# A change to a kernel

A Trainium2 kernel in raw Bass. Each change is traced through the code before it is run; then its result is given, and at the end why.

## The inputs

From the reference program:

~~~python
D_MODEL = 1024
BATCH = 1
SEQ = 256
DEPTH = 1
CHUNK = 64
EPS = 1e-6
GLA_HEADS = 4
GLA_DK = 128
GLA_DV = 128
GLA_LOWRANK = 16
GLA_TAU = 16.0
GLA_QK = GLA_HEADS * GLA_DK
GLA_V = GLA_HEADS * GLA_DV
SGU_GROUPS = 4
SGU_GROUP_DIM = 128
SGU_BLOCK = 128
SGU_W = SGU_GROUPS * SGU_GROUP_DIM
PEER_HEADS = 8
PEER_DKEY = 256
PEER_NKEYS = 128
PEER_TOPK = 16
PEER_EXPERTS = PEER_NKEYS * PEER_NKEYS
PEER_TOKEN_BLOCK = 128
IN_COLS = (GLA_QK, GLA_QK, GLA_V, GLA_V, GLA_LOWRANK, SGU_W, SGU_W, D_MODEL, D_MODEL)
IN_WIDTH = sum(IN_COLS)
ATTN_HEADS = 8
ATTN_QK_DIM = 32
ATTN_V_DIM = 2 * ATTN_QK_DIM
ATTN_WIDTH = ATTN_HEADS * ATTN_V_DIM
Q_BLOCK = 128
SSM_HEADS = 16
SSM_HEAD_DIM = 64
SSM_WIDTH = SSM_HEADS * SSM_HEAD_DIM
SSM_GROUPS = 2
SSM_HEADS_PER_GROUP = SSM_HEADS // SSM_GROUPS
SSM_STATE = 128
CONV_WIDTH = 4
CHUNK_2 = 128
MIX_WIDTH = ATTN_WIDTH + SSM_WIDTH
D_FF = 2816
Q_COLS = ATTN_HEADS * 2 * ATTN_QK_DIM
K_COLS = ATTN_HEADS * 2 * ATTN_QK_DIM
def setup_inputs(seed=0):
    out = dict(first_inputs(seed))
    for name, value in second_inputs(seed + 1).items():
        if name != "x":
            out[name + "_2"] = value
    return out
def setup_inputs(seed=0):
    import zlib
    import numpy as np
    out = dict(_drawn_inputs(seed))
    spreads = {}
    factors = {'gla_norm_g': 7.925,
     'sgu_ln_g': 11.824,
     'sgu_ln_b': 11.82,
     'sgu_b': 8.311,
     'lambda_q1_2': 8.0,
     'lambda_k1_2': 6.248,
     'lambda_k2_2': 45.925,
     'attn_subln_g_2': 3.068,
     'conv_b_2': 3.429,
     'ffn2_post_g_2': 3.571,
     'norm2_g': 2.829}
    for name, (base, spread) in spreads.items():
        noise = np.random.default_rng([zlib.crc32(name.encode()), seed]).standard_normal(out[name].shape)
        drawn = base * np.exp(spread * noise) if base else spread * noise
        out[name] = __import__('jax').numpy.asarray(drawn.astype(out[name].dtype))
    for name, factor in factors.items():
        out[name] = (out[name] * factor).astype(out[name].dtype)
    return out
~~~

## The kernel

This version passes the check below. Parts that the changes do not touch are left out, as marked.

~~~python
import math
from contextlib import ExitStack
import concourse.bass as bass
from concourse import mybir
P = 128
T, D = 256, 1024
NT, NK = T // P, D // P
RING = 3
PART = 1024
ITEM = 2 * PART
NBUF = 3
EPS = 1e-6
GLA_H, GLA_TAU, CH = 4, 16.0, 64
LOWR = 16
PEER_H, TOPK, NKEYS = 8, 16, 128
NEG = -3.0e38
FF = 2816
NF = FF // P
AT_H, AT_D, AT_V = 8, 32, 64
LAMBDA_INIT = 0.8 - 0.6 * math.exp(0.0)
SSM_H, SSM_G, SSM_P = 16, 2, 64
XC = 12
CONVW = 4
# ... lines 24 to 30 left out
FFI = 3 * NF // 2
# ... lines 32 to 34 left out
ITEMS = FFB0 + FFI
S_WQ, S_EXP = 40, 56
S_FFA = S_EXP + 2 * P
S_MIX = S_FFA + 3 * NF
S_FFB = S_MIX + 32
S_END = S_FFB + 3 * NF
COLS = {}
# ... lines 42 to 46 left out
NCOLS = _at
PART_END = {}
MAIN, USE_PART = [], {}
_parts, _counted = 0, 0
def _part(main=None, other=None):
    global _parts, _counted
    if main is None and other is None:
        _counted += 1
        PART_END[_parts] = ("part_used", _counted)
    else:
        PART_END[_parts] = other or ("main", main)
    _parts += 1
def _use(*names_who):
    for name, who in names_who:
        USE_PART[name] = _parts - 1
        MAIN.append((name, who))
def _by_feature(a, b, wa, wb):
    _part(), _part(main=a), _use((a, wa)), _part(), _part(main=b), _use((b, wb))
def _by_token(a, b, who):
    _part(), _part(), _part(), _part(main=b), _use((a, who), (b, who))
# ... lines 67 to 96 left out
def _feed_forward(base, last):
    _part(), _part(other=("gu_done", base + 1))
    for f in range(NF - 1):
        _part(), _part(other=("gu_done", base + f + 2)), _part(other=("fa_used", (NF - 1) * (base > 0) + f + 1))
    _part(main=last + "3")
    _use(*[(f"{last}{i}", "dve") for i in range(4)])
assert _parts == S_FFA
FFA_COUNT = _counted
# ... lines 105 to 117 left out
FFB_COUNT = _counted
_feed_forward(NF, "fb")
assert _parts == S_END
MAIN_AT = {name: i for i, (name, _) in enumerate(MAIN)}
T_PART = {"n1": -1, "ya": S_WQ - 1, "yb": S_WQ - 1, "mg": S_WQ - 1, "n2": S_WQ, "idx": S_EXP - 1,
          "ffa": S_FFA - 1, "mix": S_MIX - 1, "xs": S_FFB - 1, "bm": S_FFB - 1, "pt": S_FFB - 1, "att": S_FFB - 1,
          "ssm": S_FFB - 1, "ffb": S_FFB}
TSTAGES = [("n1", 4), ("ya", 2), ("yb", 2), ("mg", 4), ("n2", 4), ("idx", 2), ("ffa", 4), ("mix", 4),
           ("xs", 4), ("bm", 1), ("pt", 6), ("att", 2), ("ssm", 4), ("ffb", 4)]
T_AT, _n = {}, 0
for _name, _k in TSTAGES:
    T_AT[_name] = _n
    _n += _k
def reads_upto(i, who):
    return sum(1 for _, e in MAIN[:i + 1] if e == who)
def program(nc, x, panels1, experts, ffa, panels2, ffb, cols, w_low, w_gate_up, w_sgu, k12, w_dt,
# ... lines 134 to 136 left out
    ALU = mybir.AluOpType
    ACT = mybir.ActivationFunctionType
    AX = mybir.AxisListType.X
# ... lines 140 to 142 left out
    with ctx:
        def sb(name, shape, dt=f32):
            return ctx.enter_context(nc.sbuf_tensor(name, shape, dt))
        def sem(name):
            return ctx.enter_context(nc.semaphore(name))
        raw = sb("raw", [P, RING, ITEM])
        whi = sb("whi", [P, NBUF, PART], f32r)
        wlo = sb("wlo", [P, NBUF, PART], bf16)
        arena = sb("arena", [P, P * T])
        X = sb("X", [P, NT, D])
# ... lines 153 to 157 left out
        i1T, i2T, gT = sel[:, 0], sel[:, 1], sel[:, 2]
        ident = sb("ident", [P, P])
        iota = sb("iota", [P, P])
        C = sb("C", [P, NCOLS])
        nst = sb("nst", [P, 2, 10])
        hst = sb("hst", [P, 2, 2, 16])
        ps = ctx.enter_context(nc.psum_tensor("ps", [P, 8, 512], f32))
        def col(name, k=0):
            a, n = COLS[name]
            assert k < n
            return C[:, a + k:a + k + 1]
        class Cut:
            def __init__(self, at=0):
                self.at = at
            def __call__(self, *dims):
                n = math.prod(dims)
                v = arena[:, self.at:self.at + n]
                self.at += n
                assert self.at <= P * T, self.at
                if len(dims) == 2:
                    v = v.rearrange("p (a b) -> p a b", a=dims[0])
                if len(dims) == 3:
                    v = v.rearrange("p (a b c) -> p a b c", a=dims[0], b=dims[1])
                return v
        cut = Cut()
        XN = cut(NT, D)
        Kk, V, R, SU, SV = (cut(NT, 512) for _ in range(5))
        GA, GB = cut(NT, D), cut(NT, D)
        L, ZA, O, OSQ = (cut(NT, 512) for _ in range(4))
        ST = cut(4, GLA_H, P)
        QT = cut(4, T)
        LNG, LNB = cut(512), cut(512)
        WS = cut(4, P)
        YAT, YBT = cut(4, T), cut(4, T)
        MT = cut(NK, T)
        QP = cut(16, T)
        MDEC, WG, ALR = cut(P), cut(512), cut(T)
        C2 = cut(2)
        KS = cut(2, P)
        WL = cut(NK, LOWR)
        DEC = cut(16)
        BNS, MV = cut(NT, 6), cut(NT, 2)
        cut = Cut()
        SC = cut(16, NT, P)
        CAND = cut(NT, PEER_H, 256)
        OH = cut(P, TOPK)
        VAL = cut(NT, 16, TOPK)
        IDF = cut(NT, 16, TOPK)
        BEST = cut(NT, P)
        GS = cut(NT, P)
        IA, IB = cut(NT, P), cut(NT, P)
        I1S, I2S = cut(NT, P), cut(NT, P)
        IDX = cut(NT, 16, TOPK).bitcast(u32)
        CI = cut(NT, P).bitcast(u32)
        CIA = cut(NT, P).bitcast(u32)
        PST = cut(NT, PEER_H)
        G = arena[:, :].rearrange("p (c t) -> p c t", c=P)
        cut = Cut()
        XN2 = cut(NT, D)
        XRAW = cut(XC, T + CONVW - 1)
        XBC = cut(XC, T)
        Z = cut(NT, D)
        AQ, AK = cut(4, T), cut(4, T)
        AV = cut(NT, 512)
        XS, XD = cut(NT, D), cut(NT, D)
        PR = cut(4, 4, 384)
        AOUT = cut(NT, 512)
        YOFF = cut(D)
        BM = cut(2, P)
        CB = cut(4, P)
        MLE, MGT = cut(P), cut(P)
        DB = cut(384)
        WD = cut(NK, SSM_H)
        DT, DU, AD = cut(NT, SSM_H), cut(NT, SSM_H), cut(NT, SSM_H)
        ECUM = cut(3, SSM_H)
        SMALL = cut(3, SSM_H)
        LAM = cut(4, AT_D)
        LS = cut(8)
        AMAX, ASUM = cut(16, 2), cut(16, 2)
        PG = cut(D)
        SSTATE = cut(2, 512)
        TA0 = cut(SSM_H, P)
        prf = PR.rearrange("p a b c -> p (a b c)")
        AT = Cut(2048)(24, P)
        at_aout = 2048 + XC * (T + CONVW - 1) + XC * T + 2048 + 2048 + 1024 + 4096 + 6144
        TA = [TA0, Cut(at_aout)(SSM_H, P)]
        W = [XN2.rearrange("p a b -> p (a b)").rearrange("p (h s) -> p h s", h=SSM_H),
             prf[:, 0:2048].rearrange("p (h s) -> p h s", h=SSM_H)]
        XDS = prf[:, 2048:3072]
        ASQ = prf[:, 3072:4096].rearrange("p (t n) -> p t n", t=NT)
        SSQ = prf[:, 4096:6144].rearrange("p (t n) -> p t n", t=NT)
        MIXA = AQ
        MIXS = XBC[:, 0:8, :]
        HID, HAf = sel[:, 0:2], sel[:, 2]
        FG = XBC.rearrange("p c t -> p (c t)")[:, 0:D]
        ones_slot = (EXP0 + 2) % RING
        ONE1 = raw[:, ones_slot, 0:PART].rearrange("p (b j c) -> p b j c", b=2, j=4)
        ONE2 = raw[:, ones_slot, PART:ITEM].rearrange("p (b j c) -> p b j c", b=2, j=4)
        slot_ready = [sem(f"slot_ready{s}") for s in range(RING)]
        part_hi, part_lo, part_used = sem("part_hi"), sem("part_lo"), sem("part_used")
        raw_used, xt_hi, xt_lo, xt_b = sem("raw_used"), sem("xt_hi"), sem("xt_lo"), sem("xt_b")
# ... lines 259 to 271 left out
        ya_ready, vn_ready, yb_ready, merged, masked = (sem("ya_ready"), sem("vn_ready"), sem("yb_ready"),
                                                        sem("merged"), sem("masked"))
        top_shift, top_exp, sel_ready = sem("top_shift"), sem("top_exp"), sem("sel_ready")
        one_ready, gate_mm, gate_out = sem("one_ready"), sem("gate_mm"), sem("gate_out")
        h_done, gelu_done, a_ready, a_used = sem("h_done"), sem("gelu_done"), sem("a_ready"), sem("a_used")
        gu_done, silu_done, fa_ready, fa_used = sem("gu_done"), sem("silu_done"), sem("fa_ready"), sem("fa_used")
        dt_abs, dt_ln, ad_ready = sem("dt_abs"), sem("dt_ln"), sem("ad_ready")
# ... lines 279 to 284 left out
        def bank(name):
            return ps[:, MAIN_AT[name] % 4]
        def claim(pe, name):
            i = MAIN_AT[name] - 4
            if i >= 0:
                who = MAIN[i][1]
                pe.wait_ge(main_read[who], reads_upto(i, who))
        def read_out(eng, name):
            i = MAIN_AT[name]
            who = MAIN[i][1]
            eng.wait_ge(main_read[who], reads_upto(i, who))
        def arrived(eng, name):
            eng.wait_ge(main_done, MAIN_AT[name] + 1)
            return bank(name)
        def t_bank(stage, j):
            return ps[:, 6 + (T_AT[stage] + j) % 2]
        def t_claim(pe, stage, j):
            i = T_AT[stage] + j - 2
            if i >= 0:
                t_read_wait(pe, i)
        STREAMS = ["n1", "n2", "ffa", "mix", "ffb"]
        def t_read_wait(eng, i):
            for stage, pairs in TSTAGES:
                j = i - T_AT[stage]
                if 0 <= j < pairs:
                    if stage in STREAMS:
                        eng.wait_ge(xt_lo, 4 * STREAMS.index(stage) + j + 1)
                    else:
                        before = sum(1 for s2, n2 in TSTAGES if s2 not in STREAMS for k in range(n2)
                                     if T_AT[s2] + k <= i and (T_AT[s2] + k) % 2 == i % 2)
                        eng.wait_ge(t_read[i % 2], before)
        def t_read_all(eng, stage, pairs):
            last = T_AT[stage] + pairs - 1
            for i in ((last, last - 1) if pairs > 1 else (last,)):
                t_read_wait(eng, i)
        def t_mine(who, stage, pairs):
            return [j for j in range(pairs) if (T_AT[stage] + j) % 2 == who]
        def item_of(p):
            return p // 2 if p < S_WQ else p // 2 + 8 if p < S_FFB else p // 2 + 14
        def half(item, h):
            return raw[:, item % RING, PART * h:PART * h + PART]
        def wait_part_used(eng, p):
            kind, n = PART_END[p]
            if kind == "main":
                eng.wait_ge(main_done, MAIN_AT[n] + 1)
            else:
                eng.wait_ge({"part_used": part_used, "h_done": h_done, "a_used": a_used, "gu_done": gu_done,
                             "fa_used": fa_used}[kind], n)
        def round_part(act, p):
            act.wait_ge(slot_ready[item_of(p) % RING], 16 * (item_of(p) // RING + 1))
            if p >= NBUF:
                wait_part_used(act, p - NBUF)
            act.activation(whi[:, p % NBUF, :], half(item_of(p), p % 2), ACT.Copy).then_inc(part_hi, 1)
        def rest_part(dve, p):
            dve.wait_ge(part_hi, p + 1)
            dve.tensor_tensor(wlo[:, p % NBUF, :], half(item_of(p), p % 2), whi[:, p % NBUF, :].bitcast(f32),
                              ALU.subtract).then_inc(part_lo, 1)
        block = ctx.enter_context(nc.Block())
        @block.sync
        def _(sp):
            sp.dma_start(X[:, :, :], x.rearrange("a (n p) d -> p (a n) d", p=P)).then_inc(x_in, 16)
            def wait_item_used(item):
                if RAW1 <= item < WQ0:
                    j = item - RAW1
                    if j % 2 == 0:
                        sp.wait_ge(raw_used, j // 2 + 1)
                    else:
                        sp.wait_ge(main_done, MAIN_AT[("pa3", "pb3", "ho1", "ho3")[j // 2]] + 1)
                elif RAW2 <= item < FFB0:
                    j = item - RAW2
                    if j < 5:
                        sp.wait_ge(raw_used, 4 + j + 1)
                    else:
                        sp.wait_ge(main_done, MAIN_AT["wm3"] + 1)
                else:
                    p = 2 * (item if item < RAW1 else item - 8 if item < RAW2 else item - 14) + 1
                    sp.wait_ge(part_lo, p + 1)
            def load(item, src):
                if item >= RING:
                    wait_item_used(item - RING)
                sp.dma_start(raw[:, item % RING, :], src).then_inc(slot_ready[item % RING], 16)
            for j in range(EXP0):
                load(j, panels1[j])
            def stream(item0, count, src, split0):
                for j in range(RING):
                    if item0 + j == EXP0 + 2:
                        sp.wait_ge(gate_mm, T // 4)
                    load(item0 + j, src[j])
                turns = (count - RING) // RING
                with sp.Fori(0, turns, 1) as i:
                    for s in range(RING):
                        sp.wait_ge(part_lo, i * (2 * RING) + (split0 + 2 * s + 2))
                        sp.dma_start(raw[:, (item0 + s) % RING, :], src[i * RING + (RING + s)])\
                          .then_inc(slot_ready[(item0 + s) % RING], 16)
                for j in range(RING * (turns + 1), count):
                    load(item0 + j, src[j])
            stream(EXP0, P, experts, S_EXP)
            sp.dma_start(FG, row_post[0:1, :].broadcast_to([P, D])).then_inc(final_in, 16)
            stream(FFA0, FFI, ffa, S_FFA)
            for j in range(FFB0 - MIX0):
                load(MIX0 + j, panels2[j])
            stream(FFB0, FFI, ffb, S_FFB)
            sp.wait_ge(x_new, 6)
            sp.dma_start(out.rearrange("a (n p) d -> p (a n) d", p=P), X[:, :, :]).then_inc(out_done, 16)
            sp.wait_ge(out_done, 16)
        @block.gpsimd
        def _(pool):
# ... lines 392 to 409 left out
            def stream_b(n):
                for j in range(4):
                    pool.wait_ge(xt_hi, 4 * n + j + 1)
                    pool.tensor_copy(XTb[:, 2 * j:2 * j + 2, :], XTh[:, 2 * j:2 * j + 2, :].bitcast(f32))\
                        .then_inc(xt_b, 1)
# ... lines 415 to 417 left out
                                   base=CH - 1, pattern=[[0, CH]], channel_multiplier=-1).then_inc(masked, 1)
            stream_b(0)
            stream_b(1)
            pool.wait_ge(x_new, 2)
            pool.memset(MLE, 1.0).then_inc(pool_const2, 1)
            pool.memset(MGT, 1.0).then_inc(pool_const2, 1)
            pool.memset(XRAW[:, :, 0:CONVW - 1], 0.0).then_inc(pool_const2, 1)
# ... lines 425 to 456 left out
            read_out(pool, "cum")
            pool.wait_ge(t_done, T_AT["pt"] + 6)
            pool.tensor_tensor(XDS.rearrange("p (h n) -> p h n", h=SSM_H),
                               XD[:, 0, :].rearrange("p (h n) -> p h n", h=SSM_H),
# ... lines 461 to 464 left out
        def _(pe):
            def transposes(stage, srcs):
                for j in range((len(srcs) + 3) // 4):
                    t_claim(pe, stage, j)
                    for q, s in enumerate(srcs[4 * j:4 * j + 4]):
                        last = pe.transpose(t_bank(stage, j)[:, P * q:P * q + P], s, ident[:, :])
                    last.then_inc(t_done, 1)
            def tiles(src, n):
                return [src[:, tt, P * k:P * k + P] for k in range(n) for tt in range(NT)]
            def products(out, stationary, moving, w_moving, start, stop):
                (xh, xl, xb), (wh, wl) = (stationary, moving) if w_moving else (moving, stationary)
                for n, (w, x) in enumerate(((wh, xh), (wh, xl), (wl, xb))):
                    last = pe.matmul(out, x if w_moving else w, w if w_moving else x, start=start and n == 0,
                                     stop=stop and n == 2)
                return last
            def u_part(out, p):
                wh = whi[:, p % NBUF].rearrange("p (k e) -> p k e", k=NK)
                wl = wlo[:, p % NBUF].rearrange("p (k e) -> p k e", k=NK)
                for k in range(NK):
                    last = products(out, (wh[:, k], wl[:, k]), (XTh[:, k], XTl[:, k], XTb[:, k]), False,
                                    k == 0, k == NK - 1)
                return last
            def v_part(outs, p, b, start, stop):
                last = []
                for tt in range(NT):
                    t = slice(P * tt, P * tt + P)
                    for hf in range(2):
                        c = slice(512 * hf, 512 * hf + 512)
                        last.append(products(outs[2 * tt + hf], (HAh[:, b, t], HAl[:, b, t], HAb[:, b, t]),
                                             (whi[:, p % NBUF, c], wlo[:, p % NBUF, c]), True, start, stop))
                return last
# ... lines 496 to 511 left out
            def by_feature(names, p):
                for c in range(2 * len(names)):
                    if c % 2 == 0:
                        claim(pe, names[c // 2])
                    pe.wait_ge(part_lo, p + c + 1)
                    u_part(bank(names[c // 2])[:, T * (c % 2):T * (c % 2) + T], p + c)\
                        .then_inc(main_done if c % 2 else part_used, 1)
# ... lines 519 to 539 left out
            def xt_ready(n):
                pe.wait_ge(xt_lo, 4 * n)
                pe.wait_ge(xt_b, 4 * n)
# ... lines 543 to 633 left out
            pe.wait_ge(sel_ready, 1)
            transposes("idx", [s[:, tt, :] for s in (I1S, I2S, GS) for tt in range(NT)])
            def gate_products(b):
                for j in range(4):
                    last = pe.matmul(ps[:, 4 + b, P * j:P * j + P], ONE1[:, b, j, :], ONE2[:, b, j, :], start=True,
                                     stop=True)
                last.then_inc(gate_mm, 1)
            for g in range(2):
                pe.wait_ge(one_ready, g + 1)
                gate_products(g)
            with pe.Fori(1, T // 8, 1) as pair:
                g = pair * 2
                for b in range(2):
                    pe.wait_ge(one_ready, g + (b + 1))
                    pe.wait_ge(gate_out, g + (b - 1))
                    gate_products(b)
            pe.wait_ge(gate_out, T // 4)
            exps = [bank(f"ex{i}") for i in range(4)]
            def hidden(p, b):
                u_part(ps[:, 4 + b, 0:T], p).then_inc(h_done, 1)
            def expert(n, u, b, start=False, wait_bank=True):
                pe.wait_ge(part_lo, n * 2 + (S_EXP + 3))
                pe.wait_ge(gelu_done, n + 1)
                hidden(u, b)
                output(n, u + 1, n * 2 + (S_EXP + 4), b, start)
            def output(n, p, lo, b, start=False, stop=False):
                pe.wait_ge(part_lo, lo)
                pe.wait_ge(a_ready, n + 1)
                last = v_part(exps, p, b, start, stop)
                if stop:
                    for ins in last:
                        ins.then_inc(main_done, 1)
                else:
                    last[-1].then_inc(a_used, 1)
            for i in range(4):
                claim(pe, f"ex{i}")
            for b in range(2):
                pe.wait_ge(part_lo, S_EXP + b + 1)
                hidden(S_EXP + b, b)
            UN = 2 * NBUF
# ... lines 674 to 680 left out
            def feed_forward(s0, base, outs):
                fb = base
                def gate_up(f, p, lo, b, wait_bank=True):
                    pe.wait_ge(part_lo, lo)
                    if wait_bank:
                        pe.wait_ge(fa_ready, f + (fb - 1))
                    u_part(ps[:, 4 + b, 0:T], p).then_inc(part_used, 1)
                    pe.wait_ge(part_lo, lo + 1)
                    u_part(ps[:, 4 + b, T:2 * T], p + 1).then_inc(gu_done, 1)
                def down(f, p, lo, b, start=False, stop=False):
                    pe.wait_ge(part_lo, lo)
                    pe.wait_ge(fa_ready, f + (fb + 1))
                    last = v_part([bank(name) for name in outs], p, b, start, stop)
                    if stop:
                        for ins in last:
                            ins.then_inc(main_done, 1)
                    else:
                        last[-1].then_inc(fa_used, 1)
# ... lines 699 to 701 left out
                def chunk(f, s, start=False):
                    gate_up(f + 1, s0 + 2 + 3 * s, f * 3 + (s0 + 3), (s + 1) % 2, wait_bank=not start)
                    down(f, s0 + 4 + 3 * s, f * 3 + (s0 + 5), s % 2, start=start)
# ... lines 705 to 758 left out
            def between_tokens(c):
                pe.wait_ge(ta_ready, c + 1)
                for q in range(4):
                    claim(pe, f"ss{4 * c + q}")
                    for j in range(4):
                        last = pe.matmul(bank(f"ss{4 * c + q}")[:, P * j:P * j + P], TA[c][:, 4 * q + j, :], MLE,
                                         start=True, stop=True)
                    last.then_inc(main_done, 1)
# ... lines 767 to 815 left out
        def _(act):
            steps = [0]
            parts = [0]
            def split_to(p):
                for q in range(parts[0], p + 1):
                    round_part(act, q)
                parts[0] = max(parts[0], p + 1)
            def limit(p):
                for end in (S_WQ, S_FFB, S_END):
                    if p < end:
                        return min(p + 2, end - 1)
            def take(name):
                split_to(limit(USE_PART[name]))
                act.wait_ge(main_done, MAIN_AT[name] + 1)
                return bank(name)
            def after(name):
                split_to(limit(USE_PART[name]))
                read_out(act, name)
            def turned_pair(stage, j):
                split_to(limit(T_PART[stage]))
                act.wait_ge(t_done, T_AT[stage] + j + 1)
            def link(ins):
                steps[0] += 1
                ins.then_inc(act_step, 1)
                act.wait_ge(act_step, steps[0])
            def read_done(ins):
                ins.then_inc(main_read["act"], 1)
            def norm_stats(i, parts):
                for n, part in enumerate(parts):
                    w = part.shape[-1]
                    last = act.activation(XN.rearrange("p t d -> p (t d)")[:, w * n:w * n + w], part, ACT.Square,
                                          accum_out=nst[:, i % 2, n:n + 1])
                last.then_inc(norm_sq, 1)
                act.wait_ge(norm_ms, i + 1)
                act.activation(nst[:, i % 2, 6:8], nst[:, i % 2, 4:6], ACT.Sqrt).then_inc(norm_sd, 1)
            def head_root(i, n):
                act.wait_ge(head_ms, i + 1)
                act.activation(hst[:, i % 2, 1, 0:n], hst[:, i % 2, 0, 0:n], ACT.Sqrt).then_inc(head_sd, 1)
            def turned(stage, pairs, dst, gain=None):
                for j in t_mine(1, stage, pairs):
                    turned_pair(stage, j)
                    for q in range(2):
                        k = 2 * j + q
                        last = act.activation(dst[:, k, :], t_bank(stage, j)[:, T * q:T * q + T], ACT.Copy,
                                              scale=1.0 if gain is None else gain(k))
                    last.then_inc(t_read[1], 1)
            def stream_hi(stage, gain):
                for j in range(4):
                    turned_pair(stage, j)
                    for q in range(2):
                        k = 2 * j + q
                        last = act.activation(XTh[:, k, :], t_bank(stage, j)[:, T * q:T * q + T], ACT.Copy,
                                              scale=col(gain, k))
                    last.then_inc(xt_hi, 1)
# ... lines 870 to 915 left out
                if h:
                    b = take(f"sc{h - 1}")
                    read_done(act.activation(SC[:, 2 * h - 2:2 * h].rearrange("p a t k -> p (a t k)"), b, ACT.Copy))
            act.wait_ge(top_shift, 1)
            act.activation(GS, GS, ACT.Exp).then_inc(top_exp, 1)
            turned_pair("idx", 1)
            act.activation(gT, t_bank("idx", 1)[:, 0:T], ACT.Copy).then_inc(t_read[1], 1)
            def gate_copy(g, b):
                src = ps[:, 4 + b, :].rearrange("p (j c) -> p c j", j=4)
                act.activation(G[:, :, bass.ds(g * 4, 4)], src, ACT.Copy).then_inc(gate_out, 1)
            with act.Fori(0, T // 8, 1) as pair:
                g = pair * 2
                for b in range(2):
                    act.wait_ge(gate_mm, g + (b + 1))
                    gate_copy(g + b, b)
            def expert_gelu(n, b, wait_read=True):
                act.wait_ge(h_done, n + 1)
                if wait_read:
                    act.wait_ge(a_ready, n - 1)
                act.activation(HID[:, b, :], ps[:, 4 + b, 0:T], ACT.Gelu_apprx_tanh).then_inc(gelu_done, 1)
            UN = 2 * NBUF
            for n in range(UN):
                split_to(S_EXP + 3 + 2 * n)
                expert_gelu(n, n % 2, wait_read=(n >= 2))
            with act.Fori(1, (P - 2) // UN, 1) as i:
                for s in range(UN):
                    n, p = i * UN + s, S_EXP + 2 + 2 * s
                    act.wait_ge(slot_ready[item_of(p) % RING], i * (2 * 16) + 16 * (item_of(p) // RING + 1))
                    act.wait_ge(a_used, n - 1)
                    act.activation(whi[:, p % NBUF, :], half(item_of(p), 0), ACT.Copy).then_inc(part_hi, 1)
                    act.wait_ge(h_done, n + 2)
                    act.activation(whi[:, (p + 1) % NBUF, :], half(item_of(p), 1), ACT.Copy).then_inc(part_hi, 1)
                    expert_gelu(n, s % 2)
            parts[0] = S_EXP + 2 * P - 2
# ... lines 950 to 957 left out
            norm_stats(3, [X[:, tt, :] for tt in range(NT)])
            act.dma_start(PG, row_post[1:2, :].broadcast_to([P, D])).then_inc(post_in, 16)
            act.dma_start(WD, w_dt).then_inc(mix_in, 16)
            act.dma_start(SMALL, row_small.rearrange("(o a) n -> o a n", o=1).broadcast_to([P, 3, SSM_H]))\
# ... lines 962 to 965 left out
            def feed_forward(s0, base):
                def silu(f, b, wait_read=True):
                    act.wait_ge(gu_done, f + (base + 1))
                    if wait_read:
                        act.wait_ge(fa_ready, f + (base - 1))
                    act.activation(HID[:, b, :], ps[:, 4 + b, 0:T], ACT.Silu).then_inc(silu_done, 1)
                used = NF - 1 if base else 0
                counted = FFB_COUNT if base else FFA_COUNT
# ... lines 974 to 1026 left out
            def to_tokens(j):
                turned_pair("xs", j)
                b = t_bank("xs", j).rearrange("p (k t n) -> p t k n", k=2, t=NT)
                dst = XS[:, :, T * j:T * j + T].rearrange("p t (k n) -> p t k n", k=2)
                act.activation(dst, b, ACT.Copy).then_inc(t_read[1], 1)
# ... lines 1032 to 1039 left out
            def decays(c):
                for q in range(4):
                    b = take(f"ss{4 * c + q}")
                    read_done(act.activation(W[c][:, 4 * q:4 * q + 4, :], b.rearrange("p (j l) -> p j l", j=4),
                                             ACT.Exp))
# ... lines 1045 to 1052 left out
            for j in t_mine(1, "pt", 6):
                turned_pair("pt", j)
                act.activation(AT[:, 4 * j:4 * j + 4, :], t_bank("pt", j).rearrange("p (a q) -> p a q", a=4),
                               ACT.Copy).then_inc(t_read[1], 1)
            decays(1)
            for g in range(2):
# ... lines 1059 to 1065 left out
            act.wait_ge(x_new, 5)
            act.dma_start(PG, row_post[3:4, :].broadcast_to([P, D])).then_inc(post_in, 16)
            norm_stats(7, [X[:, tt, :] for tt in range(NT)])
            stream_hi("ffb", "ffb")
# ... lines 1070 to 1072 left out
        def _(dve):
            steps = [0]
            parts = [0]
            def split_to(p):
                for q in range(parts[0], p + 1):
                    rest_part(dve, q)
                parts[0] = max(parts[0], p + 1)
            def limit(p):
                for end in (S_WQ, S_FFB, S_END):
                    if p < end:
                        return min(p + 2, end - 1)
            def take(name):
                split_to(limit(USE_PART[name]))
                dve.wait_ge(main_done, MAIN_AT[name] + 1)
                return bank(name)
            def after(name):
                split_to(limit(USE_PART[name]))
                read_out(dve, name)
            def turned_pair(stage, j):
                split_to(limit(T_PART[stage]))
                dve.wait_ge(t_done, T_AT[stage] + j + 1)
            def link(ins):
                steps[0] += 1
                ins.then_inc(dve_step, 1)
                dve.wait_ge(dve_step, steps[0])
            def read_done(ins):
                ins.then_inc(main_read["dve"], 1)
            def norm_scale(i, parts, gain=1.0):
# ... lines 1101 to 1105 left out
                else:
                    src = nst[:, i % 2, 0:2]
                dve.tensor_scalar(nst[:, i % 2, 4:6], src, 1.0 / D, EPS, ALU.mult, ALU.add).then_inc(norm_ms, 1)
                dve.wait_ge(norm_sd, i + 1)
                link(dve.reciprocal(nst[:, i % 2, 8:10], nst[:, i % 2, 6:8]))
                if gain != 1.0:
                    link(dve.tensor_scalar(nst[:, i % 2, 8:10], nst[:, i % 2, 8:10], gain, None, ALU.mult))
            def pre_norm(i, dst):
                norm_scale(i, 2)
                for tt in range(NT):
                    last = dve.tensor_scalar(dst[:, tt, :], X[:, tt, :], nst[:, i % 2, 8 + tt:9 + tt], None, ALU.mult)
                last.then_inc(norm_out, 1)
            def post_norm(i, names, gain, loads):
                norm_scale(i, 4, gain)
                dve.wait_ge(post_in, 16 * loads)
                for n, name in enumerate(names):
                    tt, hf = n // 2, n % 2
                    read_done(dve.scalar_tensor_tensor(XN2[:, tt, 512 * hf:512 * hf + 512], bank(name),
                                                       nst[:, i % 2, 8 + tt:9 + tt], PG[:, 512 * hf:512 * hf + 512],
                                                       ALU.mult, ALU.mult))
                dve.wait_ge(main_read["dve"], reads_upto(MAIN_AT[names[-1]], "dve"))
                dve.tensor_tensor(X[:, :, :], X[:, :, :], XN2, ALU.add).then_inc(x_new, 1)
            def head_scale(i, n, width, gain=1.0):
                dve.tensor_scalar(hst[:, i % 2, 0, 0:n], hst[:, i % 2, 0, 0:n], 1.0 / width, EPS, ALU.mult, ALU.add)\
                   .then_inc(head_ms, 1)
                dve.wait_ge(head_sd, i + 1)
                link(dve.reciprocal(hst[:, i % 2, 1, 0:n], hst[:, i % 2, 1, 0:n]))
                if gain != 1.0:
                    link(dve.tensor_scalar(hst[:, i % 2, 1, 0:n], hst[:, i % 2, 1, 0:n], gain, None, ALU.mult))
                return hst[:, i % 2, 1, 0:n]
            def turned(stage, pairs, dst, gain=None):
                for j in t_mine(0, stage, pairs):
                    turned_pair(stage, j)
                    for q in range(2):
                        k = 2 * j + q
                        src = t_bank(stage, j)[:, T * q:T * q + T]
                        if gain is None:
                            last = dve.tensor_copy(dst[:, k, :], src)
                        else:
                            last = dve.tensor_scalar(dst[:, k, :], src, gain(k), None, ALU.mult)
                    last.then_inc(t_read[0], 1)
            def stream_lo(stage, gain, n):
                for j in range(4):
                    turned_pair(stage, j)
                    dve.wait_ge(xt_hi, 4 * n + j + 1)
                    for q in range(2):
                        k = 2 * j + q
                        last = dve.scalar_tensor_tensor(XTl[:, k, :], t_bank(stage, j)[:, T * q:T * q + T],
                                                        col(gain, k), XTh[:, k, :].bitcast(f32), ALU.mult,
                                                        ALU.subtract)
                    last.then_inc(xt_lo, 1)
# ... lines 1157 to 1241 left out
            after("pb3")
            dve.tensor_tensor(XN, GA, GB, ALU.add).then_inc(merged, 1)
            turned("mg", 4, MT)
            for i in range(4):
# ... lines 1246 to 1267 left out
                for k in range(n):
                    ins = dve.max_index(indices[k][:, 8:16], values[k][:, 8:16], rows[k])
                link(ins)
            four = [P, PEER_H, TOPK, TOPK]
            sq = [P, TOPK, TOPK]
            for h in range(PEER_H):
                after(f"sc{h}")
# ... lines 1275 to 1291 left out
            link(dve.tensor_scalar(CI, CI, 15, None, ALU.bitwise_and))
            dve.tensor_copy(IA, CIA)
            link(dve.tensor_copy(IB, CI))
            for tt in range(NT):
                for side, (rank, dst) in enumerate(((IA, I1S), (IB, I2S))):
                    three = [P, P, TOPK]
                    link(dve.tensor_tensor(OH, rank[:, tt, :].unsqueeze(2).broadcast_to(three),
                                           iota[:, 0:TOPK].unsqueeze(1).broadcast_to(three), ALU.is_equal))
                    oh = OH.rearrange("p (h k) j -> p h k j", h=PEER_H)
                    idf = IDF[:, tt].rearrange("p (h s) k -> p h s k", s=2)[:, :, side, :]
                    link(dve.tensor_tensor(oh, oh, idf.unsqueeze(2).broadcast_to(four), ALU.mult))
                    link(dve.tensor_reduce(dst[:, tt, :], OH, AX, ALU.add))
            dve.wait_ge(top_exp, 1)
            pst = PST.rearrange("p t h -> p (t h)")
            link(dve.tensor_reduce(pst, gs, AX, ALU.add))
            link(dve.reciprocal(pst, pst))
            dve.tensor_tensor(gs, gs, pst.unsqueeze(2).broadcast_to([P, NT * PEER_H, TOPK]), ALU.mult)\
               .then_inc(sel_ready, 1)
            turned_pair("idx", 0)
            dve.tensor_copy(i1T, t_bank("idx", 0)[:, 0:T])
            link(dve.tensor_copy(i2T, t_bank("idx", 0)[:, T:2 * T]))
            dve.sem_inc(t_read[0], 1)
            t_read_wait(dve, T_AT["idx"] + 1)
            def one_hots(g, b):
                for j in range(4):
                    t1 = bass.ds(g * 4 + j, 1)
                    dve.tensor_scalar(ONE1[:, b, j, :], iota[:, :], i1T[:, t1], None, ALU.is_equal)
                    ins = dve.tensor_scalar(ONE2[:, b, j, :], iota[:, :], i2T[:, t1], gT[:, t1], ALU.is_equal,
                                            ALU.mult)
                ins.then_inc(one_ready, 1)
            for g in range(2):
                one_hots(g, g)
            with dve.Fori(1, T // 8, 1) as pair:
                g = pair * 2
                for b in range(2):
                    dve.wait_ge(gate_mm, g + (b - 1))
                    one_hots(g + b, b)
            def expert_gate(n, b, wait_used=True):
                dve.wait_ge(gelu_done, n + 1)
                if wait_used or n:
                    dve.wait_ge(a_ready, n)
                dve.tensor_tensor(HAf, HID[:, b, :], G[:, n, :], ALU.mult).then_inc(dve_hidden, 1)
                dve.wait_ge(dve_hidden, n * 2 + 1)
                if wait_used:
                    dve.wait_ge(a_used, n - 1)
                dve.tensor_copy(HAb[:, b, :], HAf)
                dve.tensor_copy(HAh[:, b, :], HAf).then_inc(dve_hidden, 1)
                dve.wait_ge(dve_hidden, n * 2 + 2)
                dve.tensor_tensor(HAl[:, b, :], HAf, HAh[:, b, :].bitcast(f32), ALU.subtract).then_inc(a_ready, 1)
            UN = 2 * NBUF
# ... lines 1342 to 1345 left out
            with dve.Fori(1, (P - 2) // UN, 1) as i:
                for s in range(UN):
                    n, p = i * UN + s, S_EXP + 2 + 2 * s
                    for j in range(2):
                        dve.wait_ge(part_hi, n * 2 + (S_EXP + 3 + j))
                        dve.tensor_tensor(wlo[:, (p + j) % NBUF, :], half(item_of(p), j),
                                          whi[:, (p + j) % NBUF, :].bitcast(f32), ALU.subtract).then_inc(part_lo, 1)
                        if j == 0:
                            expert_gate(n, s % 2)
# ... lines 1355 to 1479 left out
            def weights(c):
                after(f"ss{4 * c + 3}")
                for g in range(2):
                    w = W[c][:, 8 * g:8 * g + 8, :]
                    dve.tensor_tensor(w, w, CB[:, 2 * c + g, :].unsqueeze(1).broadcast_to([P, 8, P]), ALU.mult)\
                       .then_inc(w_ready, 1)
# ... lines 1486 to 1542 left out
def kernel(**inputs):
# ... lines 1544 to 1547 left out
    def items(parts):
        return parts.reshape(-1, 2, P, PART).transpose(0, 2, 1, 3).reshape(-1, P, ITEM)
    def tok(w):
        return items(w.reshape(4, 2, P, 512).transpose(0, 2, 1, 3).reshape(4, P, PART))
    def feat(w):
        return items(w.reshape(NK, P, 4, P).transpose(2, 1, 0, 3).reshape(4, P, PART))
    def wide(w):
        return items(w.reshape(4, P, D))
    def features(v, n):
        return v.reshape(n, P).T
# ... lines 1558 to 1568 left out
    def ffn(n):
        gu = np.stack([a[f"ffn{n}_w_{w}_2"][0].reshape(NK, P, NF, P).transpose(2, 1, 0, 3).reshape(NF, P, PART)
                       for w in ("gate", "up")], axis=1)
        down = a[f"ffn{n}_w_down_2"][0].reshape(NF, 1, P, D)
        steps = np.concatenate([gu[1:], down[:-1]], axis=1).reshape(-1, P, PART)
        return items(np.concatenate([gu[0], steps, down[-1]]))
# ... lines 1575 to 1578 left out
    cols = np.concatenate([
        features(a["norm1_g"][0], 8), features(a["norm2_g"][0], 8), features(a["gla_norm_g"][0], 4),
        features(a["ffn1_pre_g_2"][0], 8), features(a["mix_pre_g_2"][0], 8), features(a["ffn2_pre_g_2"][0], 8),
        np.tile(a["attn_subln_g_2"][0], 2)[:, None], features(a["ssm_norm_g_2"][0], 8),
# ... lines 1583 to 1599 left out
    args = [nc.dram_tensor(n, v.shape, mybir.dt.from_np(v.dtype), kind="ExternalInput").ap()
            for n, v in arrays.items()]
    out = nc.dram_tensor("out", (1, T, D), mybir.dt.float32, kind="ExternalOutput").ap()
# ... lines 1603 to 1606 left out
~~~

## The check

Each version is built for the chip and then run in the instruction-level simulator with its race detector on. The run must end, and the outputs must be finite and agree with the reference within bounds. A version can fail by a data race, a semaphore race, a deadlock, NaN or inf, wrong values, a read of memory that it has not written, or a refusal by the build. The simulator fills memory that was never written with NaN and refuses most reads of bytes that still belong to an earlier tile.

## Change 1, to the kernel above

~~~diff
--- before.py
+++ after.py
@@ -13,6 +13,8 @@
 GLA_H, GLA_TAU, CH = 4, 16.0, 64
 LOWR = 16
 PEER_H, TOPK, NKEYS = 8, 16, 128
+ONES = 8
+BY_ACT = 5
 NEG = -3.0e38
 FF = 2816
 NF = FF // P
@@ -200,7 +202,7 @@
         cut = Cut()
         SC = cut(16, NT, P)
         CAND = cut(NT, PEER_H, 256)
-        OH = cut(P, TOPK)
+        PICK = cut(TOPK * NT * P // 2).bitcast(bf16).rearrange("p (j n) -> p j n", j=TOPK)
         VAL = cut(NT, 16, TOPK)
         IDF = cut(NT, 16, TOPK)
         BEST = cut(NT, P)
@@ -251,8 +253,9 @@
         HID, HAf = sel[:, 0:2], sel[:, 2]
         FG = XBC.rearrange("p c t -> p (c t)")[:, 0:D]
         ones_slot = (EXP0 + 2) % RING
-        ONE1 = raw[:, ones_slot, 0:PART].rearrange("p (b j c) -> p b j c", b=2, j=4)
-        ONE2 = raw[:, ones_slot, PART:ITEM].rearrange("p (b j c) -> p b j c", b=2, j=4)
+        ONE1 = whi[:, 0:2].rearrange("p b (j c) -> p b j c", j=ONES)
+        HOT2 = wlo[:, 0:2].rearrange("p b (j c) -> p b j c", j=ONES)
+        ONE2 = raw[:, ones_slot].rearrange("p (b j c) -> p b j c", b=2, j=ONES)
         slot_ready = [sem(f"slot_ready{s}") for s in range(RING)]
         part_hi, part_lo, part_used = sem("part_hi"), sem("part_lo"), sem("part_used")
         raw_used, xt_hi, xt_lo, xt_b = sem("raw_used"), sem("xt_hi"), sem("xt_lo"), sem("xt_b")
@@ -272,7 +275,8 @@
         ya_ready, vn_ready, yb_ready, merged, masked = (sem("ya_ready"), sem("vn_ready"), sem("yb_ready"),
                                                         sem("merged"), sem("masked"))
         top_shift, top_exp, sel_ready = sem("top_shift"), sem("top_exp"), sem("sel_ready")
-        one_ready, gate_mm, gate_out = sem("one_ready"), sem("gate_mm"), sem("gate_out")
+        hot_ready, one_ready, one_scaled = sem("hot_ready"), sem("one_ready"), sem("one_scaled")
+        gate_mm, gate_out = sem("gate_mm"), sem("gate_out")
         h_done, gelu_done, a_ready, a_used = sem("h_done"), sem("gelu_done"), sem("a_ready"), sem("a_used")
         gu_done, silu_done, fa_ready, fa_used = sem("gu_done"), sem("silu_done"), sem("fa_ready"), sem("fa_used")
         dt_abs, dt_ln, ad_ready = sem("dt_abs"), sem("dt_ln"), sem("ad_ready")
@@ -335,9 +339,9 @@
             if p >= NBUF:
                 wait_part_used(act, p - NBUF)
             act.activation(whi[:, p % NBUF, :], half(item_of(p), p % 2), ACT.Copy).then_inc(part_hi, 1)
-        def rest_part(dve, p):
-            dve.wait_ge(part_hi, p + 1)
-            dve.tensor_tensor(wlo[:, p % NBUF, :], half(item_of(p), p % 2), whi[:, p % NBUF, :].bitcast(f32),
+        def rest_part(eng, p):
+            eng.wait_ge(part_hi, p + 1)
+            eng.tensor_tensor(wlo[:, p % NBUF, :], half(item_of(p), p % 2), whi[:, p % NBUF, :].bitcast(f32),
                               ALU.subtract).then_inc(part_lo, 1)
         block = ctx.enter_context(nc.Block())
         @block.sync
@@ -368,7 +372,7 @@
             def stream(item0, count, src, split0):
                 for j in range(RING):
                     if item0 + j == EXP0 + 2:
-                        sp.wait_ge(gate_mm, T // 4)
+                        sp.wait_ge(gate_mm, T // ONES)
                     load(item0 + j, src[j])
                 turns = (count - RING) // RING
                 with sp.Fori(0, turns, 1) as i:
@@ -418,6 +422,9 @@
                                    base=CH - 1, pattern=[[0, CH]], channel_multiplier=-1).then_inc(masked, 1)
             stream_b(0)
             stream_b(1)
+            pool.wait_ge(part_lo, S_WQ)
+            for p in range(S_WQ, S_EXP):
+                rest_part(pool, p)
             pool.wait_ge(x_new, 2)
             pool.memset(MLE, 1.0).then_inc(pool_const2, 1)
             pool.memset(MGT, 1.0).then_inc(pool_const2, 1)
@@ -634,20 +641,22 @@
             pe.wait_ge(sel_ready, 1)
             transposes("idx", [s[:, tt, :] for s in (I1S, I2S, GS) for tt in range(NT)])
             def gate_products(b):
-                for j in range(4):
-                    last = pe.matmul(ps[:, 4 + b, P * j:P * j + P], ONE1[:, b, j, :], ONE2[:, b, j, :], start=True,
-                                     stop=True)
+                for j in range(ONES):
+                    last = pe.matmul(ps[:, 4 + 2 * b + j // 4, P * (j % 4):P * (j % 4) + P],
+                                     ONE1[:, b, j, :].bitcast(f32), ONE2[:, b, j, :], start=True, stop=True)
                 last.then_inc(gate_mm, 1)
             for g in range(2):
                 pe.wait_ge(one_ready, g + 1)
+                pe.wait_ge(one_scaled, g + 1)
                 gate_products(g)
-            with pe.Fori(1, T // 8, 1) as pair:
+            with pe.Fori(1, T // (2 * ONES), 1) as pair:
                 g = pair * 2
                 for b in range(2):
                     pe.wait_ge(one_ready, g + (b + 1))
+                    pe.wait_ge(one_scaled, g + (b + 1))
                     pe.wait_ge(gate_out, g + (b - 1))
                     gate_products(b)
-            pe.wait_ge(gate_out, T // 4)
+            pe.wait_ge(gate_out, T // ONES)
             exps = [bank(f"ex{i}") for i in range(4)]
             def hidden(p, b):
                 u_part(ps[:, 4 + b, 0:T], p).then_inc(h_done, 1)
@@ -821,7 +830,7 @@
                     round_part(act, q)
                 parts[0] = max(parts[0], p + 1)
             def limit(p):
-                for end in (S_WQ, S_FFB, S_END):
+                for end in (S_WQ, S_EXP, S_FFB, S_END):
                     if p < end:
                         return min(p + 2, end - 1)
             def take(name):
@@ -916,18 +925,31 @@
                 if h:
                     b = take(f"sc{h - 1}")
                     read_done(act.activation(SC[:, 2 * h - 2:2 * h].rearrange("p a t k -> p (a t k)"), b, ACT.Copy))
+            split_to(S_EXP)
             act.wait_ge(top_shift, 1)
             act.activation(GS, GS, ACT.Exp).then_inc(top_exp, 1)
             turned_pair("idx", 1)
             act.activation(gT, t_bank("idx", 1)[:, 0:T], ACT.Copy).then_inc(t_read[1], 1)
+            t_read_wait(act, T_AT["idx"] + 1)
+            def gate_scale(g, b):
+                act.wait_ge(hot_ready, g + 1)
+                for j in range(BY_ACT):
+                    last = act.activation(ONE2[:, b, j, :], HOT2[:, b, j, :], ACT.Copy,
+                                          scale=gT[:, bass.ds(g * ONES + j, 1)])
+                last.then_inc(one_scaled, 1)
             def gate_copy(g, b):
-                src = ps[:, 4 + b, :].rearrange("p (j c) -> p c j", j=4)
-                act.activation(G[:, :, bass.ds(g * 4, 4)], src, ACT.Copy).then_inc(gate_out, 1)
-            with act.Fori(0, T // 8, 1) as pair:
+                act.wait_ge(gate_mm, g + 1)
+                src = ps[:, 4 + 2 * b:6 + 2 * b, :].rearrange("p k (j c) -> p c (k j)", j=4)
+                act.activation(G[:, :, bass.ds(g * ONES, ONES)], src, ACT.Copy).then_inc(gate_out, 1)
+            gate_scale(0, 0)
+            gate_scale(1, 1)
+            gate_copy(0, 0)
+            with act.Fori(1, T // (2 * ONES), 1) as pair:
                 g = pair * 2
                 for b in range(2):
-                    act.wait_ge(gate_mm, g + (b + 1))
-                    gate_copy(g + b, b)
+                    gate_scale(g + b, b)
+                    gate_copy(g + (b - 1), 1 - b)
+            gate_copy(T // ONES - 1, 1)
             def expert_gelu(n, b, wait_read=True):
                 act.wait_ge(h_done, n + 1)
                 if wait_read:
@@ -1075,10 +1097,11 @@
             parts = [0]
             def split_to(p):
                 for q in range(parts[0], p + 1):
-                    rest_part(dve, q)
+                    if not S_WQ <= q < S_EXP:
+                        rest_part(dve, q)
                 parts[0] = max(parts[0], p + 1)
             def limit(p):
-                for end in (S_WQ, S_FFB, S_END):
+                for end in (S_WQ, S_EXP, S_FFB, S_END):
                     if p < end:
                         return min(p + 2, end - 1)
             def take(name):
@@ -1268,7 +1291,6 @@
                 for k in range(n):
                     ins = dve.max_index(indices[k][:, 8:16], values[k][:, 8:16], rows[k])
                 link(ins)
-            four = [P, PEER_H, TOPK, TOPK]
             sq = [P, TOPK, TOPK]
             for h in range(PEER_H):
                 after(f"sc{h}")
@@ -1292,36 +1314,45 @@
             link(dve.tensor_scalar(CI, CI, 15, None, ALU.bitwise_and))
             dve.tensor_copy(IA, CIA)
             link(dve.tensor_copy(IB, CI))
-            for tt in range(NT):
-                for side, (rank, dst) in enumerate(((IA, I1S), (IB, I2S))):
-                    three = [P, P, TOPK]
-                    link(dve.tensor_tensor(OH, rank[:, tt, :].unsqueeze(2).broadcast_to(three),
-                                           iota[:, 0:TOPK].unsqueeze(1).broadcast_to(three), ALU.is_equal))
-                    oh = OH.rearrange("p (h k) j -> p h k j", h=PEER_H)
-                    idf = IDF[:, tt].rearrange("p (h s) k -> p h s k", s=2)[:, :, side, :]
-                    link(dve.tensor_tensor(oh, oh, idf.unsqueeze(2).broadcast_to(four), ALU.mult))
-                    link(dve.tensor_reduce(dst[:, tt, :], OH, AX, ALU.add))
+            ranks3 = [P, NT * PEER_H, TOPK]
+            for side, (rank, dst) in enumerate(((IA, I1S), (IB, I2S))):
+                rank = rank.rearrange("p t (h k) -> p (t h) k", h=PEER_H)
+                idf = IDF.rearrange("p t (h s) k -> p (t h) s k", s=2)[:, :, side, :]
+                for j in range(TOPK):
+                    ins = dve.scalar_tensor_tensor(PICK[:, j, :].rearrange("p (n k) -> p n k", k=TOPK), rank, float(j),
+                                                   idf[:, :, j:j + 1].broadcast_to(ranks3), ALU.is_equal, ALU.mult)
+                link(ins)
+                for n in (8, 4, 2):
+                    link(dve.tensor_tensor(PICK[:, 0:n, :], PICK[:, 0:n, :], PICK[:, n:2 * n, :], ALU.add))
+                link(dve.tensor_tensor(dst.rearrange("p t k -> p (t k)"), PICK[:, 0, :], PICK[:, 1, :], ALU.add))
             dve.wait_ge(top_exp, 1)
             pst = PST.rearrange("p t h -> p (t h)")
             link(dve.tensor_reduce(pst, gs, AX, ALU.add))
             link(dve.reciprocal(pst, pst))
             dve.tensor_tensor(gs, gs, pst.unsqueeze(2).broadcast_to([P, NT * PEER_H, TOPK]), ALU.mult)\
                .then_inc(sel_ready, 1)
+            split_to(S_EXP)
             turned_pair("idx", 0)
             dve.tensor_copy(i1T, t_bank("idx", 0)[:, 0:T])
             link(dve.tensor_copy(i2T, t_bank("idx", 0)[:, T:2 * T]))
             dve.sem_inc(t_read[0], 1)
             t_read_wait(dve, T_AT["idx"] + 1)
             def one_hots(g, b):
-                for j in range(4):
-                    t1 = bass.ds(g * 4 + j, 1)
-                    dve.tensor_scalar(ONE1[:, b, j, :], iota[:, :], i1T[:, t1], None, ALU.is_equal)
+                def hots(out, idx, n):
+                    shape = [P, n, P]
+                    return dve.tensor_tensor(out, iota[:, :].unsqueeze(1).broadcast_to(shape),
+                                             idx[:, bass.ds(g * ONES, n)].unsqueeze(2).broadcast_to(shape),
+                                             ALU.is_equal)
+                hots(HOT2[:, b, 0:BY_ACT, :], i2T, BY_ACT).then_inc(hot_ready, 1)
+                hots(ONE1[:, b], i1T, ONES)
+                for j in range(BY_ACT, ONES):
+                    t1 = bass.ds(g * ONES + j, 1)
                     ins = dve.tensor_scalar(ONE2[:, b, j, :], iota[:, :], i2T[:, t1], gT[:, t1], ALU.is_equal,
                                             ALU.mult)
                 ins.then_inc(one_ready, 1)
             for g in range(2):
                 one_hots(g, g)
-            with dve.Fori(1, T // 8, 1) as pair:
+            with dve.Fori(1, T // (2 * ONES), 1) as pair:
                 g = pair * 2
                 for b in range(2):
                     dve.wait_ge(gate_mm, g + (b - 1))
~~~

### Trace

1. Hunks in order.
 - Constants `ONES = 8`, `BY_ACT = 5`.
 - `OH` (2048 fp32) becomes `PICK`, the same bytes as bf16 [16, 256].
 - `ONE1` moves to `whi[:, 0:2]`; new `HOT2` is in `wlo[:, 0:2]`; `ONE2` takes a whole raw slot.
 - New semaphores `hot_ready`, `one_scaled`.
 - `rest_part` takes any engine; sp waits `gate_mm` for T // ONES.
 - Pool does the low halves of parts 40..55; `part_lo` gets a second incrementer.
 - PE gate products: 8 per group, banks 4,5 or 6,7.
 - `limit` on act and dve gains the end S_EXP; both gain `split_to(S_EXP)`.
 - Act gains `gate_scale`; `gate_copy` spans two banks.
 - Dve skips parts 40..55, picks expert ids through `PICK`, and builds one-hots by broadcast.

2. `PICK`: `cut(TOPK * NT * P // 2)` is 2048 words, so later cuts keep their places. Bitcast gives 4096 bf16, 16 rows of 256. `rank` merges t (step 128) with h (step 16, count 8), which is legal. `idf` merges t (step 256) with h (step 32, count 8), also legal. All three operands are [P, 16, 16]. Row j holds (rank == j) * IDF[t, h, side, j], and the old code computed the same terms over its last axis. Key indices are at most 127, exact in bf16, with one non-zero term per sum.

3. Are the in-place halving adds ordered? n = 8 adds rows 8..15 to 0..7, then 4, then 2, then rows 0+1 into `dst`, each through `link`. The 16 writes before them have one link on the last. VectorE is a strict FIFO and that link covers the last writer. Side 1 rewrites `PICK` only after the linked final add. `four` is removed; the left-out part of the score loop might name it, and the printed lines show no remaining use.

4. Pool low halves: can increments of `part_lo` mix? Dve does parts 0..39, giving 40. Pool runs `pool.wait_ge(part_lo, S_WQ)`, so it starts only at 40, then raises it to 56. Dve's next increment is part 56, at `split_to(S_EXP)` after `sel_ready`. By then dve has passed `after("sc7")`, which needs the act read of sc7, its matmul, the query products and so `part_lo` >= 56. The three runs of increments are totally ordered.

5. Pool legality and hazards. `tensor_tensor` subtract reads `raw` and `whi` and writes `wlo`, all SBUF; GpSimd may do that. Pool waits `part_hi` p+1. Act wrote `whi` slot p % 3 only after `wait_part_used(p - 3)`, and PE reached that only after `part_lo` p-2. So neither `wlo` nor `whi` is overwritten early. Sp reloads a slot by `part_lo` (item 31 waits for item 28, `part_lo` >= 42), which now counts pool's reads.

6. Can pool's new place deadlock? Before it stand `stream_b(0)` and `stream_b(1)`. The latter needs `xt_hi` 5..8, from act in stage n2. There act runs `split_to(limit(40))` = 42, rounding 40, 41, 42, which wait for uses of parts 37, 38, 39 and for `slot_ready` of items 28 and 29. Those do not need pool's low halves. Part 43 waits for part 40's use, with `xt_b` already given by pool. What follows on pool waits `x_new` 2, much later. No cycle.

7. The slots borrowed. 54 % 3 = 0, 55 % 3 = 1, 56 % 3 = 2. Early rounding of part 56 uses slot 2 of `whi` and `wlo`; `ONE1` and `HOT2` lie in slots 0 and 1, whose parts PE finished before the last scores. Without the new S_EXP end, `limit(55)` would give 57 and slot 0 would be filled; with it, 55. Raw: item 36 is slot 0, 37 is slot 1, 38 is slot 2 = `ones_slot`. Its former item 35 holds parts 54, 55, already consumed at `part_lo` 56. Item 38 loads at `gate_mm` 32, when every product has read `ONE2`.

8. Part 56 needs `slot_ready[0]` for item 36, whose load waits for item 33, `part_lo` 52. Sp issues 36 and 37 before blocking. Part 57 overwrites `whi` slot 0 only after act's last `gate_copy(31, 1)`, which waits `gate_mm` 32. Dve writes `wlo` slot 0 after that `part_hi`, so after act's `HOT2` reads. The dve expert prologue is left out in part; its `split_to` bookkeeping continues from 57.

9. Loop trips. First: dve one_hots(0), (1) raise `hot_ready` and `one_ready` to 2; act scales 0 and 1, then copies 0 at `gate_mm` 1. Pair 1: dve group 2 waits `gate_mm` 1, group 3 waits 2; act does scale 2, copy 1, scale 3, copy 2. PE group 2 waits `one_ready` 3, `one_scaled` 3, `gate_out` 1. Pair 8, b = 0, group 16: dve waits `gate_mm` 15, PE `gate_out` 15 (copies 0..14, and act copied 14 before scale 16). Pair 15: scale 30, copy 29, scale 31, copy 30, then copy 31. Copy g-1 needs PE group g-1, which needs `gate_out` g-2, already supplied. All totals are 32, matching sp and PE.

10. `ONE2[b, 0:5]` by act versus PE's read two groups before: act waits `hot_ready`, raised after dve waited for those matmuls. `HOT2[b]` rewritten by dve: that same `gate_mm` wait implies PE's `one_scaled` wait, so act's reads are over. Elements 5..7 come from dve under `one_ready`; 0..4 from act under `one_scaled`. All 8 are written.

11. PSUM. Group b = 1 uses banks 6, 7, also the transpose banks. Pairs idx 0 and 1 are T_AT 16 and 17, banks 6 and 7. Dve copies bank 6 with a link and waits `t_read_wait(dve, 17)` for act's read of bank 7 before any `one_ready`. Next transposes follow PE's `gate_out` 32. Act reads one pair while PE writes the other. The "(k j)" merge has steps 512 = 4 * 128, giving [P, 128, 8], and `G` takes 8 tokens. The Trainium skill says trn2 can read several PSUM banks in one instruction.

12. `gT` as act's own scale operand: is it visible? `t_read_wait(act, T_AT["idx"] + 1)` waits `t_read[1]` for 5 (indices 5, 7, 9, 11, 17), so the copy has landed. `Copy` with a [P, 1] scale is already used in `stream_hi`; a loop-held offset for it on act is new, though dve has used such offsets for the same tensor.

13. Types: `ONE1` is written f32r with 0 or 1, exact, and read through `bitcast(f32)` beside fp32 `ONE2`. `HOT2` in bf16 is exact; the gate is multiplied in fp32. `G` covers the arena, but its first write follows `gate_mm` 1, after idx transposes and dve's last arena reads.

14. Weighing: nothing found breaks. The riskiest new access is the one-hot storage in `whi`/`wlo` slots 0 and 1 next to part splitting, closed by the S_EXP end in `limit` and `gate_copy(T // ONES - 1, 1)`. Second is the shared `part_lo`, closed by `pool.wait_ge(part_lo, S_WQ)` and dve's late part 56. Residual doubt lies with unseen lines and the build's view of the dynamic scale. The forecast is a pass.

Verdict before the run: it passes the check (chance of passing: 86 in 100).

### Result

The version passed the check.

## Why change 1 passed

A near version failed with a semaphore race:

~~~text
SemaphoreRace: DVE (I-5988) increments semaphore 104:part_lo from 56 to 57 and is not ordered after PE (I-1690)'s wait for it >= 55, which can be met by Pool (I-383) (incremented it to 55) and also by this update: on hardware the wait may pass after either.
~~~

From that version to this one:

~~~diff
--- before.py
+++ after.py
@@ -831,5 +831,5 @@
                 parts[0] = max(parts[0], p + 1)
             def limit(p):
-                for end in (S_WQ, S_EXP + 1, S_FFB, S_END):
+                for end in (S_WQ, S_EXP, S_FFB, S_END):
                     if p < end:
                         return min(p + 2, end - 1)
@@ -926,4 +926,5 @@
                     b = take(f"sc{h - 1}")
                     read_done(act.activation(SC[:, 2 * h - 2:2 * h].rearrange("p a t k -> p (a t k)"), b, ACT.Copy))
+            split_to(S_EXP)
             act.wait_ge(top_shift, 1)
             act.activation(GS, GS, ACT.Exp).then_inc(top_exp, 1)
@@ -1101,5 +1102,5 @@
                 parts[0] = max(parts[0], p + 1)
             def limit(p):
-                for end in (S_WQ, S_EXP + 1, S_FFB, S_END):
+                for end in (S_WQ, S_EXP, S_FFB, S_END):
                     if p < end:
                         return min(p + 2, end - 1)
@@ -1331,4 +1332,5 @@
             dve.tensor_tensor(gs, gs, pst.unsqueeze(2).broadcast_to([P, NT * PEER_H, TOPK]), ALU.mult)\
                .then_inc(sel_ready, 1)
+            split_to(S_EXP)
             turned_pair("idx", 0)
             dve.tensor_copy(i1T, t_bank("idx", 0)[:, 0:T])
~~~

The likeliest break was `part_lo`, now raised by two engines: Pool for parts 40 to 55, DVE for the rest. A bare count is safe only if, for each of PE's waits up to 56, DVE adds part 56 after that wait or after the increments that it counts.

In the near version `limit` ended at `S_EXP + 1`, so a use part of 54 or 55 gave `min(p + 2, end - 1)` = 56. Act could then round part 56 once part 53 was used and item 36 had landed, and DVE's `rest_part` waited only for `part_hi` 57. Neither waits for Pool's increment to 55 or for PE to pass `part_lo` 55. Hence the message: DVE's 56 to 57 is unordered with PE's wait, which Pool's increment to 55 also meets. With Pool at 54, DVE's increment could release PE before `wlo` of part 54 is written.

Here both limits stop at 55. Act's `split_to(S_EXP)` follows `take("sc7")`, and DVE's follows `after("sc7")` and `sel_ready`, so PE is past its query-part waits. Pool's start is held by `pool.wait_ge(part_lo, S_WQ)`. The deciding rule, that a wait met by one increment must not also be satisfiable by another that is unordered with that increment and with the wait, comes from the message; the ordering comes from the code.

The trace in hindsight. The forecast was right. Step 4 decided it: it orders DVE's parts, Pool's 16 parts and then part 56, which is the order the near version broke. Step 7 gave the limit value, 55 instead of 57, but used it for the slots, not for the semaphore. Step 4 rests in part on left-out PE lines for the queries and scores, and step 8 on the left-out DVE expert prologue. The pass settles that the build accepts act's loop-held `scale` offset and the one-hot operands; it says nothing of the chip.

To carry over. When a second engine takes over some increments of a counting semaphore, check at both handovers that the next incrementer starts only after the earlier one has finished or the waiter has passed its waits, including any look-ahead such as `limit`.
